# A change to a kernel

A Trainium2 kernel in raw Bass. Each change is traced through the code before it is run; then its result is given, and at the end why.

## The inputs

From the reference program:

~~~python
D_MODEL = 2048
BATCH = 1
SEQ = 512
DEPTH = 2
HEAD_DIM = 128
ROPE_DIM = HEAD_DIM // 4
ROPE_THETA = 500000.0
Q_BLOCK = 128
NSA_HEADS = 6
NSA_KV_HEADS = 2
NSA_GROUP = NSA_HEADS // NSA_KV_HEADS
CMP_LEN = 32
CMP_STRIDE = 16
SLC_LEN = 64
SLC_TOPK = 16
WINDOW = 512
FORCE_BONUS = 1.0e4
GDN_HEADS = 6
GDN_CONV = 4
GDN_CHUNK = 64
SB_HEADS = 4
NSA_W = NSA_HEADS * HEAD_DIM
KV_W = NSA_KV_HEADS * HEAD_DIM
GDN_W = GDN_HEADS * HEAD_DIM
SB_W = SB_HEADS * HEAD_DIM
MIX_W = NSA_W + GDN_W + SB_W
IN_SPLITS = (NSA_W, KV_W, KV_W, KV_W, KV_W, KV_W, KV_W, 3 * NSA_HEADS, NSA_W,
             3 * GDN_W, GDN_HEADS, GDN_HEADS, GDN_W,
             SB_W, SB_W, SB_W, SB_W)
IN_COLS = sum(IN_SPLITS)
DEEPNORM_ALPHA = (2 * DEPTH) ** 0.25
DEEPNORM_BETA = (8 * DEPTH) ** -0.25
LN_EPS = 1e-5
RMS_EPS = 1e-6
NEG_INF = -1e30
kernel_name = 'hybrid_nsa_gdn_stickbreak_trunk'
~~~

The reference program's inputs, by name, type and shape:

~~~text
x: float32 [1, 512, 2048]
c: float32 [1, 2048]
positions: int32 [1, 512]
w_mod: float32 [2, 2048, 6144]
b_mod: float32 [2, 6144]
w_in: float32 [2, 2048, 8222]
w_out: float32 [2, 2048, 2048]
ln_g: float32 [2, 2048]
ln_b: float32 [2, 2048]
cmp_pe_k: float32 [2, 32, 128]
cmp_pe_v: float32 [2, 32, 128]
cmp_w1_k: float32 [2, 4096, 128]
cmp_w2_k: float32 [2, 128, 128]
cmp_w1_v: float32 [2, 4096, 128]
cmp_w2_v: float32 [2, 128, 128]
gdn_conv_w: float32 [2, 4, 2304]
gdn_a_log: float32 [2, 6]
gdn_dt_bias: float32 [2, 6]
gdn_norm_g: float32 [2, 128]
~~~

## The kernel

This version passes the check below. Parts that the changes do not touch are left out, as marked.

~~~python
from contextlib import ExitStack
import numpy as np
import concourse.bass as bass
from concourse import mybir
F32 = mybir.dt.float32
F32R = mybir.dt.float32r
I32 = mybir.dt.int32
ALU = mybir.AluOpType
ACT = mybir.ActivationFunctionType
AX = mybir.AxisListType.X
P = 128
DEPTH, SEQ, DM, HD = 2, 512, 2048, 128
ROPE_HALF, ROPE_THETA = 16, 500000.0
KVH, GROUP, CMP_LEN, CMP_STRIDE = 2, 3, 32, 16
GDN_H, TAPS, CHUNK, HALF_C = 6, 4, 128, 64
# ... lines 16 to 30 left out
TT = SEQ // P
# ... lines 32 to 37 left out
def mixed(tiles, m_each, m_first=0):
    items, m = [], m_first
    for i, t in enumerate(tiles):
        for half in range(2):
# ... lines 42 to 50 left out
LOT = 4
# ... lines 52 to 79 left out
def order_sb(tiles, mods):
    items, m = [], 0
    for j in range(2 * tiles):
        n = mods * (j + 1) // (2 * tiles) - m - (tiles == 2 and mods > 0 and j < 3)
        items += [("C", *divmod(j, 2))] + [("M", m + i) for i in range(n)]
        m += n
    return items
ORDER_SB = [[order_sb(len(tiles), 8 if l < DEPTH - 1 else 0) for tiles in SB_TILES] for l in range(DEPTH)]
def stream_index():
    keys = []
    for l in range(DEPTH):
# ... lines 91 to 94 left out
        for items in [FIRST_TILE] + [GDN_ITEMS] * GDN_H + [SB_ITEMS] * (SB_H - 2) + [SB_2_ITEMS, SB_3_ITEMS]:
            for kind, *at in items:
                keys.append(("mod", l, 2, at[0] + 2 * k) if kind == "M" else ("lot", l, lot + at[0], at[1]))
            lot += sum(item[0] == "C" for item in items) // 2
# ... lines 99 to 101 left out
STREAM = stream_index()
def order_lots(l):
    keys, lot, k = [], 0, 0
    for items in [FIRST_TILE] + [GDN_ITEMS] * GDN_H + ORDER_SB[l]:
        for kind, *at in items:
            keys.append(("mod", l, 2, at[0] + 2 * k) if kind == "M" else ("lot", l, lot + at[0], at[1]))
        lot += sum(item[0] == "C" for item in items) // 2
        k += sum(item[0] == "M" for item in items) // 2
# ... lines 110 to 116 stand in the diff
EARLY_LOADS = SMALL_HALVES + 2 * EARLY
SMALL_LOADS = (0, 1, 8, 12)
def early_load(piece, tile):
    return 2 + tile if piece == 0 else SMALL_LOADS[piece + 1] + 1 + tile // 2
def piece_of(k):
    return next(p for p, (_, end) in enumerate(PIECES) if k < end)
LAST_ORDER = (0, 1, 2, 3, 6, 7, 4, 5)
# ... lines 124 to 126 left out
def layout(l):
    group = len(ORDER_C)
    at, n = {"group": SMALL_HALVES, "group_len": group}, SMALL_HALVES + KVH * group
    at["first"] = n
# ... lines 131 to 142 left out
SMALL = {"w2": 2 * HD, "taps": TAPS * 18, "norm_g": 1, "pe": 2 * CMP_LEN,
# ... lines 144 to 148 left out
def constants():
    r = np.arange(P)
    row, col = r[:, None], r[None, :]
    blocks = {
        "ident": (row == col),
        "ones": np.ones((P, P)),
        "after": (row > col),
        "causal": np.where(col <= row, 0.0, NEG),
        "past": (row < col),
# ... lines 158 to 166 stand in the diff
    seen = (np.arange(N_CMP) * CMP_STRIDE + CMP_LEN - 1)[None, None, :] <= t
    blocks["cmp_add"] = np.where(seen, 0.0, NEG).reshape(P, -1)
    blocks["cmp_mul"] = seen.reshape(P, -1)
    blocks["sum4"] = (row % 32 == col[:, :N_CMP])
    inv = np.float32(ROPE_THETA) ** (-np.arange(ROPE_HALF, dtype=np.float32) * np.float32(2.0)
                                     / np.float32(2 * ROPE_HALF))
    misc = np.zeros((P, 2))
    misc[:2 * ROPE_HALF, 0] = np.tile(inv, 2)
    misc[:2 * ROPE_HALF, 1] = np.repeat([-1.0, 1.0], ROPE_HALF)
    blocks["misc"] = misc
    at, where = 0, {}
    for name, b in blocks.items():
        where[name] = (at, b.shape[1])
        at += b.shape[1]
    return np.concatenate([np.asarray(b, np.float32) for b in blocks.values()], 1), where
def build(nc, x, positions, c, b_mod, mod0, small_cols, stream, small, lns, const, out, where, layers=DEPTH):
    x_norm = nc.dram_tensor("x_norm", (TT, P, DM), F32, kind="Internal").ap()
    ctx = ExitStack()
    with ctx:
# ... lines 186 to 197 left out
        raw = sb("raw", [P, LOT, TAPS - 1 + SEQ])
        arena = sb("arena", [P, 20, SEQ])
        state = sb("state", [P, HD])
        inv_T = sb("inv_T", [P, SEQ])
# ... lines 202 to 219 left out
        def C(name, parts=P):
            at, n = where[name]
            return cst[0:parts, at:at + n]
# ... lines 223 to 228 left out
        ident, ones = C("ident"), C("ones")
# ... lines 230 to 236 left out
        bank = [ctx.enter_context(nc.psum_tensor(f"bank{i}", [P, SEQ], F32)) for i in range(8)]
        PJ, SB_, TB, OB, MB = bank[0:2], bank[2:4], bank[4:6], bank[6], bank[7]
# ... lines 239 to 241 left out
        def A(i, parts=P):
            return arena[0:parts, i, :]
        def tiles(ap):
            return ap.rearrange("p (t n) -> p t n", t=TT)
        def over(ap, shape):
            return ap.broadcast_to(shape)
        BIG, NARROW, LOWER = (P, TT, P), (P, TT, HALF_C), (HALF_C, TT, HALF_C)
        NW = TT * HALF_C
        TOP, LOW = slice(0, HALF_C), slice(HALF_C, P)
        def narrow(ap):
            return ap[:, 0:NW].rearrange("p (t n) -> p t n", t=TT)
        def own(ap, half):
            at = (TOP, LOW)[half]
            return tiles(ap)[at, :, at]
        def cross(ap):
            return tiles(ap)[TOP, :, LOW]
# ... lines 258 to 263 left out
        def zbuf(k):
            return raw[:, k % LOT, TAPS - 1:]
        rope_a, rope_b = A(16, 32), A(17, 32)
        cmp_s = A(18)[:, 0:TT * N_CMP].rearrange("p (t n) -> p t n", t=TT)
        cmp_p = A(18)[:, 256:256 + TT * N_CMP].rearrange("p (t n) -> p t n", t=TT)
        cmp_pT = A(19, N_CMP)
        semaphores = {}
        def S(name):
            if name not in semaphores:
                semaphores[name] = ctx.enter_context(nc.semaphore(name))
# ... lines 274 to 279 stand in the diff
        lastT = last_CT[:, :].rearrange("p (t n) -> p t n", t=TT)
        hid_tanh = A(19)[:, 0:2 * N_CMP].rearrange("p (a n) -> p a n", a=2)
        hid_sum = SB_[0][:, 0:64].rearrange("p (a n) -> p a n", a=2)[:, :, 0:N_CMP]
        CREDITS = {"mod_used": NS, "split_used": 2, "p_copied": 1, "rot_used": 1, "exp_done": 1,
                   "pt_ready": 1, "pv_done": 1, "y_ready": 1, "sz_ready": 1,
                   "o_used": 8, "rec_vn": 1, "rec_state": 1, "lb_ready": 1,
                   "sb_exp": 1, "sb_pv": 1, "mod_copied": 2,
# ... lines 287 to 296 left out
        for name in ["const_in", "x_in", "small_in", "ln_in", "x_stored", "bmod_in", "slot_in0", "slot_in1", "slot_in2", "slot_in3",
                     "side_in0", "side_in1", "side_in2", "side_in3"]:
            S(name)
        block = ctx.enter_context(nc.Block())
        def spread(n, weights):
            at = [round(n * sum(weights[:s]) / sum(weights)) for s in range(len(weights) + 1)]
            return [b - a for a, b in zip(at, at[1:])]
# ... lines 304 to 310 stand in the diff
        nsa_fill = [4, 4, 3, 3, 3, 3, 2, 2, 3, 3, 2]
        def ended(fill, s):
            return range(sum(fill[:s]) // KT, sum(fill[:s + 1]) // KT)
        def parts(fill, s):
            a, b = sum(fill[:s]), sum(fill[:s + 1])
            spans = [(i, max(a - i * KT, 0), min(b - i * KT, KT)) for i in range(sum(fill) // KT)]
# ... lines 317 to 341 left out
        def mod_load(i):
            piece, n = (0, i) if i < 16 else (1 + (i - 16) // 8, (i - 16) % 8)
            rows = 2 if piece == 0 else 4
            part, j = divmod(n, KT // rows)
# ... lines 346 to 349 left out
        def _(sp):
# ... lines 351 to 354 left out
            def load_mod(i):
                piece, part, rows, k, cols = mod_load(i)
# ... lines 357 to 363 left out
            def load_early(j):
# ... lines 365 to 369 left out
                elif j < SMALL_LOADS[2]:
                    sp.dma_start(ring[:, slot, :], stream[STREAM[("C", 0, 0, j - 2, 0)]]).then_inc(S(f"slot_in{slot}"), 16)
                else:
                    pair, quarter = divmod(j - SMALL_LOADS[2], 4)[::-1]
                    first, cols = STREAM[("C", 0, 0, 2 * (pair - 1), 0)] + 1, slice(quarter * SEQ, (quarter + 1) * SEQ)
# ... lines 375 to 434 left out
            for half in range(2):
                cols = slice(half * HALF, (half + 1) * HALF)
                sp.wait_ge(S("dve_out"), TT + half)
# ... lines 438 to 440 left out
        def _(pe):
# ... lines 442 to 464 left out
            def column_tile(tile, split, b, k0, k1):
                for k in range(k0, k1):
                    half, i = divmod(k, KT // 2)
                    if k == 0:
                        pe.wait_ge(S("p_copied"), tile)
                    if i == 0 or k == k0:
                        pe.wait_ge(S("split_ready"), split + half + 1)
# ... lines 472 to 498 left out
            def reduce_piece(piece):
                first, end = PIECES[piece]
                pe.wait_ge(S("mod_sum"), piece + 1)
                if piece:
                    pe.wait_ge(S("z_ready"), z_at(first - 1))
# ... lines 504 to 530 left out
            def early_tile(piece, tile, i0=0, i1=None):
                first, end = PIECES[piece]
# ... lines 533 to 582 left out
            for l in range(layers):
# ... lines 584 to 606 left out
                def group(g):
# ... lines 608 to 631 left out
                    def turn_v(which, src):
                        pe.wait_ge(S("cmp_parts"), G * 2 + which + 1)
                        transposes(TB[which], src).then_inc(S("vT_done"), 1)
# ... lines 635 to 747 left out
                def front(h, part):
                    F = l * GDN_H + h
                    if part == "norm_k":
                        pe.wait_ge(S("gdn_sq"), F + 1)
                        mm(MB[:, :], ones, A(2), start=True, stop=True).then_inc(S("gdn_norm"), 1)
                    if part == "decay":
                        pe.wait_ge(S("gdn_coef"), F + 1)
                        for t in range(TT):
                            last = tr(SB_[1][:, t * P:(t + 1) * P], coef_h[:, 3, t:t + 1].broadcast_to((P, P)), ident)
                        last.then_inc(S("gdn_gcb"), 1)
                def tail(h):
                    pe.wait_ge(S("gdn_both_sq"), l * GDN_H + h + 1)
                    mm(SB_[1][:, :], ones, A(13), start=True, stop=True).then_inc(S("gdn_no"), 1)
                def delta(h, first, last):
                    D = l * GDN_H + h
                    def ready(name):
                        pe.wait_ge(S(name), D + 1)
                    for s in range(GDN_STEPS):
                        lot_products(l, h, gdn_fill, s)
                        if s == 0:
                            ready("gdn_k")
                            pe.wait_ge(S("rec_state"), after("rec_state", D * 5))
                            each_tile(TB[1], A(0), A(0)).then_inc(S("gdn_kk"), 1)
                            pe.wait_ge(S("gdn_silu"), D * 2 + 2)
                            each_tile(SB_[0], A(7), A(0)).then_inc(S("gdn_qk"), 1)
                            transposes(TB[0], A(0)).then_inc(S("gdn_kT"), 1)
                        if s == 1:
                            ready("gdn_egb")
                            ready("gdn_lower")
                            transposes(MB, A(3)).then_inc(S("gdn_lT"), 1)
                            if not first:
                                tail(h - 1)
                        if s == 2:
                            ready("gdn_lT_copied")
                            ready("gdn_intra")
# ... lines 783 to 796 stand in the diff
                                    pe.wait_ge(S("y_ready"), after("y_ready", l * 16 + NSA_H + h))
# ... lines 798 to 804 stand in the diff
                            for t in range(TT):
                                for rows in (TOP, LOW):
# ... lines 807 to 813 stand in the diff
                                          start=True, stop=True)
                            made.then_inc(S("gdn_TCT"), 1)
                        if s == REC - 1:
                            pe.wait_ge(S("gdn_Tt"), D * 2 + 2)
                            each_tile(TB[0], A(1), inv_T).then_inc(S("gdn_w"), 1)
                        if REC <= s < GDN_STEPS - 1:
                            i, second = (s - REC) // 2, (s - REC) % 2
                            at = slice(i * P, (i + 1) * P)
                            if not second:
                                mm(SB_[0][:, 0:HD], inv_T[:, at], A(8)[:, at], start=True, stop=False)
                                if i == 0:
                                    ready("gdn_w_copied")
                                    ready("gdn_qh")
                                    ready("gdn_i_copied")
                                pe.wait_ge(S("rec_state"), after("rec_state", D * 5 + i + 1))
                                mm(SB_[0][:, 0:HD], A(18)[:, at], state[:, :],
                                   start=False, stop=True).then_inc(S("rec_v"), 1)
                                mm(OB[:, at], state[:, :], A(6)[:, at], start=True, stop=False)
                                if not last:
                                    front(h + 1, ("norm_k", "decay", None, None)[i])
                            else:
                                pe.wait_ge(S("rec_vn"), after("rec_vn", D * 4 + i + 1))
                                mm(TB[i % 2][:, 0:HD], A(9)[:, at], vnew[:, i % 2, :],
                                   start=True, stop=True).then_inc(S("rec_kv"), 1)
                                made = mm(OB[:, at], vnew[:, i % 2, :], A(16)[:, at], start=False, stop=True)
                                if i == TT - 1:
                                    made.then_inc(S("gdn_o"), 1)
                        if s == GDN_STEPS - 1 and last:
                            tail(h)
# ... lines 843 to 845 left out
                for part, k, end in (("decay", 0, 4), ("norm_k", 4, 10), (None, 10, KT)):
                    column_tile(tile_of_lot(l, 1), split_of_lot(l, 1), 0, k, end)
                    front(0, part)
                for h in range(GDN_H):
                    delta(h, h == 0, h == GDN_H - 1)
                def stick(h):
                    B = l * SB_H + h
                    last_head = h == SB_H - 1
                    for s in range(SB_STEPS):
# ... lines 855 to 860 left out
                        if s == (2 if last_head else 0):
                            pe.wait_ge(S("p_copied"), after("p_copied", tile_of_lot(l, GDN_H + h) + 3))
                            transposes(MB, raw[:, 2, TAPS - 1:]).then_inc(S("sb_vT"), 1)
# ... lines 864 to 941 left out
        def _(act):
            def fn(*args, **kw):
                made = act.activation(*args, **kw)
                act.drain()
                return made
            def copy_tile(split, dst, b):
                act.wait_ge(S("split_used"), after("split_used", split))
                fn(dst, PJ[b][:, :], ACT.Copy).then_inc(S("p_copied"), 1)
# ... lines 950 to 966 left out
            fn(rope_cs[:, 1, :], rope_cs[:, 1, :], ACT.Sin, scale=C("misc", 32)[:, 1:2]).then_inc(S("act_ready"), 1)
            for piece, (first, end) in enumerate(PIECES):
# ... lines 969 to 971 left out
                fn(h_mod[:, 1, first:end], XB[:, 0:n], ACT.Copy).then_inc(S("z_ready"), 1)
                for k in range(first, end):
# ... lines 974 to 978 left out
                    fn(h_hi[:, k, :], zbuf(k), ACT.Copy).then_inc(S("h_hi_ready"), 1)
                    if k == LAST_PIECE:
                        start_sums(sums_before[0] + 1, acc[0:1, :], 1, 0)
            def early_copy(tile):
                copied_at = early_load(len(PIECES) - 1, tile) + 1
                act.wait_ge(S("split_used"), after("split_used", copied_at))
                fn(early_dst[tile], EB[tile][:, :], ACT.Copy).then_inc(S("p_copied"), 1)
            for l in range(layers):
                for k in range(KT if l else 0):
# ... lines 988 to 997 left out
                    fn(h_hi[:, k, :], A(16 + k % 4), ACT.Copy).then_inc(S("h_hi_ready"), 1)
# ... lines 999 to 1001 left out
                fn(A(16, N_SMALL), (OB if l else MB)[0:N_SMALL, :], ACT.Copy).then_inc(S("small_copied"), 1)
# ... lines 1003 to 1028 left out
                def group(g):
# ... lines 1030 to 1041 left out
                    def copy_parts(which):
                        slot, turn = side_place(l, g, ("D", which * NS + NS - 1))
                        act.wait_ge(S(f"side_free{slot}"), after(f"side_free{slot}", turn + 1))
                        fn(cmp_part[:, which, :], TB[which][:, 0:HD], ACT.Copy).then_inc(S("cmp_parts"), 1)
                    def swap_halves(j, x, n):
                        act.wait_ge(S("rot_used"), after("rot_used", G * 6 + j))
                        for half in range(2):
                            act.dma_start(rope_a[half * ROPE_HALF:(half + 1) * ROPE_HALF, 0:n],
                                          x[(1 - half) * ROPE_HALF:(2 - half) * ROPE_HALF, 0:n]).then_inc(S("rot_done"), 16)
# ... lines 1051 to 1053 left out
                    def copy_v(which, dst):
                        act.wait_ge(S("vT_done"), G * 2 + which + 1)
                        fn(dst, TB[which][:, :], ACT.Copy).then_inc(S("v_ready"), 1)
# ... lines 1057 to 1125 left out
                def front(h, part):
                    F = l * GDN_H + h
                    if part == "tanh_k":
                        act.wait_ge(S("gdn_conv"), F * 3 + 1)
                        fn(A(2), A(0), ACT.Tanh, scale=0.5).then_inc(S("gdn_tanh"), 1)
                    if part == "tanh_q":
                        act.wait_ge(S("gdn_conv"), F * 3 + 2)
                        fn(A(3), A(7), ACT.Tanh, scale=0.5).then_inc(S("gdn_tanh"), 1)
                    if part == "square_k":
                        act.wait_ge(S("gdn_silu"), F * 2 + 1)
                        fn(A(2), A(0), ACT.Square).then_inc(S("gdn_sq"), 1)
                    if part == "square_q":
                        act.wait_ge(S("gdn_silu"), F * 2 + 2)
                        act.wait_ge(S("y_ready"), after("y_ready", l * 16 + NSA_H + h))
                        fn(A(15), A(7), ACT.Square, scale=HD * RMS_EPS ** 0.5).then_inc(S("gdn_qsq"), 1)
                    if part == "norm_k":
                        act.preload_act_table_set("natural_log_exp_and_others")
                        act.wait_ge(S("gdn_norm"), F + 1)
                        fn(A(2), MB[:, :], ACT.Ln, scale=0.25, bias=tiny[:, 32:33])
                        fn(A(2), A(2), ACT.Exp, scale=-0.5, bias=tiny[:, 34:35]).then_inc(S("gdn_rsqrt"), 1)
                    if part == "decay":
                        act.wait_ge(S("gdn_d"), F + 1)
                        fn(A(5), A(5), ACT.Exp, scale=-1.0).then_inc(S("gdn_decay"), 1)
                def tail(h):
                    act.wait_ge(S("gdn_no"), l * GDN_H + h + 1)
                    fn(A(15), SB_[1][:, :], ACT.Ln, scale=1.0 / HD, bias=tiny[:, 35:36])
                    fn(A(15), A(15), ACT.Exp, scale=-0.5, bias=tiny[:, 34:35]).then_inc(S("gdn_ro"), 1)
                def delta(h, first, last):
                    D = l * GDN_H + h
                    def ready(name):
                        act.wait_ge(S(name), D + 1)
                    for s in range(GDN_STEPS):
                        if s < GDN_STEPS - 1:
                            copy_ended(l, h, gdn_fill, s)
                        if s == 0:
                            ready("gdn_gcb")
                            act.wait_ge(S("rec_state"), after("rec_state", D * 5))
                            fn(A(4), SB_[1][:, :], ACT.Exp).then_inc(S("gdn_egb"), 1)
                        if s == 1:
                            ready("gdn_lT")
                            for half in range(2):
                                fn(lT_n[(TOP, LOW)[half]], own(MB, half), ACT.Copy)
                                fn(lT_swapped[(LOW, TOP)[half]], own(MB, half), ACT.Copy)
                            fn(lastT, cross(MB), ACT.Copy).then_inc(S("gdn_lT_copied"), 1)
                            if not first:
                                tail(h - 1)
                        if s == 2:
                            ready("gdn_iT")
                            fn(A(16), MB[:, :], ACT.Copy).then_inc(S("gdn_i_copied"), 1)
                            act.wait_ge(S("gdn_conv"), D * 3 + 3)
                            fn(A(5), A(10), ACT.Tanh, scale=0.5).then_inc(S("gdn_vtanh"), 1)
# ... lines 1177 to 1194 stand in the diff
                            fn(vnew[:, i % 2, :], SB_[0][:, 0:HD], ACT.Copy).then_inc(S("rec_vn"), 1)
                            if not last:
                                front(h + 1, ("norm_k", None, None, "decay")[i])
                        if s == GDN_STEPS - 1:
                            ready("gdn_o")
                            fn(A(13), OB[:, :], ACT.Square).then_inc(S("gdn_osq"), 1)
                            if last:
                                tail(h)
                            copy_ended(l, h, gdn_fill, s)
                for part in ("tanh_k", "square_k", "tanh_q", "norm_k", "decay"):
                    front(0, part)
# ... lines 1206 to 1208 left out
                def stick(h):
                    B = l * SB_H + h
                    last = h == SB_H - 1
                    for s in range(SB_STEPS):
# ... lines 1213 to 1218 left out
                        if s == (0, 0, 3, TT + 1)[h]:
                            fn(A(4), raw[:, 3, TAPS - 1:], ACT.Tanh, scale=0.5).then_inc(S("sb_ztanh"), 1)
                            if not last:
                                act.preload_act_table_set("natural_log_exp_and_others")
                        if s < TT:
# ... lines 1224 to 1226 left out
                            fn(e, SB_[s % 2][:, 0:w], ACT.Abs)
# ... lines 1228 to 1234 left out
                        if last and s == TT + 1:
                            for k in range(MIX_T - 1):
                                fn(h_hi[:, k, :], yT[:, k, :], ACT.Copy).then_inc(S("y_hi"), 1)
# ... lines 1238 to 1240 left out
                fn(h_hi[:, MIX_T - 1, :], yT[:, MIX_T - 1, :], ACT.Copy).then_inc(S("y_hi"), 1)
# ... lines 1242 to 1257 left out
                for j in range(LATE, KT // 2):
# ... lines 1259 to 1261 left out
                    fn(late_half(0, j), ring[:, p % NS, :], ACT.Copy).then_inc(S("late_hi"), 1)
# ... lines 1263 to 1280 left out
        def _(pool):
# ... lines 1282 to 1294 left out
            M, Ad = ALU.mult, ALU.add
            def ts(*args):
                pool.tensor_scalar(*args)
                pool.drain()
# ... lines 1299 to 1335 left out
            for l in range(layers):
# ... lines 1337 to 1349 left out
                split_items(FIRST_TILE, l, "first", n1)
# ... lines 1351 to 1366 left out
                    pool.sem_inc(S(f"raw_free{j % NS}"), 1)
        @block.vector
        def _(dve):
            def drained(op):
                def run(*args, **kw):
                    made = op(*args, **kw)
# ... lines 1373 to 1381 stand in the diff
                fill(sums, 0.0).then_inc(S("acc_zero"), 1)
            dve.wait_ge(S("const_in"), 48)
            dve.wait_ge(S("pool_ready"), 1)
            dve.wait_ge(S("act_ready"), 1)
            stt(cact[:, 1, :], cact[:, 0, :], 1.0, cact[:, 1, :], Ad, M)
            ts(cact[:, 1, :], cact[:, 1, :], 0.5, None, M)
            cp(mask_r[:, 0, :], ident)
            cp(mask_r[:, 1, :], C("causal"))
            def rope(j_count, x32, n, at):
# ... lines 1391 to 1393 left out
                tt(x32, rope_a[:, 0:n], rope_b[:, 0:n], Ad).then_inc(S("roped"), 1)
                dve.sem_inc(S("rot_used"), 1)
            dve.wait_ge(S("bmod_in"), 32)
            for i in range(2 * KT):
                piece, part, rows, k, cols = mod_load(i)
                sums, w = acc0[part][:, cols], 4 * SEQ // rows
                dve.wait_ge(S(f"side_in{i % NS}"), (i // NS + 1) * 16)
                for a in range(rows):
                    made = stt(sums, mod_ring[:, i % NS, a * w:(a + 1) * w], cact[:, 1, k + a:k + a + 1], sums, M, Ad)
# ... lines 1403 to 1405 left out
            def add_mods(l, g, j):
                for m in ORDER_MODS[l][g][j]:
# ... lines 1408 to 1413 left out
                    stt(sums, side[:, slot, :], cact[:, 1, k:k + 1], sums, M, Ad).then_inc(S(f"side_free{slot}"), 1)
            dve.wait_ge(S("mod_done"), len(PIECES))
            fill(acc[:, :], 0.0).then_inc(S("acc_zero"), 1)
# ... lines 1417 to 1419 left out
            def add_mod(m, items, l, kind, more=0, k_first=0):
# ... lines 1421 to 1425 left out
                stt(part, ring[:, slot, :], cact[:, 1, k], part, M, Ad).then_inc(S(f"raw_free{slot}"), 1)
            for l in range(layers):
# ... lines 1428 to 1433 left out
                for k in range(KT + 2 if l else 0):
# ... lines 1435 to 1438 left out
                    if k >= 2:
                        j = k - 2
                        dve.wait_ge(S("h_hi_ready"), l * KT + j + 1)
                        tt(h_lo[:, j, :], A(16 + j % 4), h_hi[:, j, :].bitcast(F32), Su).then_inc(S("h_ready"), 1)
# ... lines 1443 to 1447 left out
                tt(ga, small[:, :, 24:30], over(small_part("dt_bias").unsqueeze(1), small_shape), Ad).then_inc(S("ga_ready"), 1)
# ... lines 1449 to 1455 left out
                stt(coef[:, 0, :, :], sp_, -1.0, over(ea[:, :].unsqueeze(1), small_shape), M, M).then_inc(S("g_ready"), 1)
# ... lines 1457 to 1468 left out
                if not has_next:
                    fill(acc[:, :], 0.0).then_inc(S("acc_zero"), 1)
                def group(g):
                    G, early = l * KVH + g, l == 0 and g == 0
                    if has_next and not early:
                        fill(acc[:, :], 0.0).then_inc(S("acc_zero"), 1)
# ... lines 1475 to 1477 left out
                    for which in range(2):
# ... lines 1479 to 1483 left out
                        tt(blocks_kv[which][:, 0:CMP_LEN * N_CMP].rearrange("p (t n) -> p t n", n=N_CMP), windows,
                           over(peT[:, which, :].unsqueeze(2), (P, CMP_LEN, N_CMP)), Ad).then_inc(S("blocks_ready"), 1)
                    first = CMP_LEN - 1
                    cmp_at = slice(first, first + (N_CMP - 1) * CMP_STRIDE + 1, CMP_STRIDE)
                    def hidden_silu():
                        dve.wait_ge(S("cmp_tanh"), G + 1)
                        stt(cmpb[:, 2:4, 0:N_CMP], hid_tanh, 1.0, hid_sum, Ad, M).then_inc(S("hidT_ready"), 1)
# ... lines 1491 to 1514 left out
                    def silu_z(H, dst):
                        dve.wait_ge(S("z_tanh"), H + 1)
                        stt(dst, z_tanh, 1.0, z_raw, Ad, M).then_inc(S("sz_ready"), 1)
                    for r in range(GROUP):
                        H = G * GROUP + r
                        for s in range(NSA_STEPS):
                            if s == 0:
# ... lines 1522 to 1528 left out
                                tt(cmp_s, cmp_s, over(mx.unsqueeze(2), shape), Su).then_inc(S("cmp_scored2"), 1)
# ... lines 1530 to 1535 left out
                                tt(cmp_p, cmp_s, over(sm.unsqueeze(2), shape), M).then_inc(S("cmp_probs"), 1)
                            if r == 0 and s == 2:
                                silu_z(H, szq[0])
                            if 1 <= s <= 8:
# ... lines 1540 to 1543 left out
                                ts(tiny[:, u:u + 1], tiny[:, 30:31], -SCALE, None, M).then_inc(S("max_ready"), 1)
# ... lines 1545 to 1548 left out
                                if s == 1:
                                    dve.wait_ge(S("cmp_pT"), H + 1)
                                    cp(cmp_pT, TB[0][0:N_CMP, :]).then_inc(S("cmp_pT_ready"), 1)
# ... lines 1552 to 1573 left out
                if has_next:
                    fill(acc[:, :], 0.0).then_inc(S("acc_zero"), 1)
                else:
                    sync().then_inc(S("mod_sum"), 1)
                per_token = lambda i: over(coef_h[:, i, :].unsqueeze(2), BIG)
# ... lines 1579 to 1591 left out
                def front(h, part):
                    F = l * GDN_H + h
                    if part == "conv_k0":
                        one_head = slice(h, h + 1)
                        cp(coef_h[:, :, :], coef[:, :, :, one_head].rearrange("p a t h -> p (a t) h").rearrange(
                            "p (a t) h -> p a (t h)", t=TT)).then_inc(S("gdn_coef"), 1)
                        cp(conv_h[:, :, :].rearrange("p t x -> p (t x)"),
                           conv_heads[:, :, one_head].rearrange("p k h -> p (k h)"))
                        conv(h, 0, 0, 1, 0, 2)
                    if part == "conv_k1":
                        conv(h, 0, 0, 1, 2, TAPS)
                    if part == "conv_q0":
                        conv(h, 1, 7, 0, 0, 2)
                    if part == "conv_q1":
                        conv(h, 1, 7, 0, 2, TAPS)
                    if part == "silu_k":
                        dve.wait_ge(S("gdn_tanh"), F * 2 + 1)
                        stt(A(0), A(2), 1.0, A(0), Ad, M).then_inc(S("gdn_silu"), 1)
                    if part == "silu_q":
                        dve.wait_ge(S("gdn_tanh"), F * 2 + 2)
                        stt(A(7), A(3), 1.0, A(7), Ad, M).then_inc(S("gdn_silu"), 1)
                        conv(h, 2, 10, 2, 0, 1)
                    if part == "conv_v":
                        conv(h, 2, 10, 2, 1, TAPS)
                    if part == "key":
                        dve.wait_ge(S("gdn_rsqrt"), F + 1)
                        tt(A(0), A(0), A(2), M).then_inc(S("gdn_k"), 1)
                    if part == "decay":
                        dve.wait_ge(S("gdn_gcb"), F + 1)
                        tt(tiles(A(5)), tiles(SB_[1][:, :]), per_token(3), Su)
                        ts(A(5), A(5), 0.0, None, Mx).then_inc(S("gdn_d"), 1)
                    if part == "weigh":
                        dve.wait_ge(S("gdn_decay"), F + 1)
                        tt(tiles(A(2)), tiles(A(5)), per_token(1), M)
                        tt(tiles(A(17)), tiles(A(5)), over(C("incl").unsqueeze(1), BIG), M)
                def both_squares(h):
                    dve.wait_ge(S("gdn_qsq"), l * GDN_H + h + 1)
                    dve.wait_ge(S("gdn_osq"), l * GDN_H + h + 1)
                    tt(A(13), A(13), A(15), Ad).then_inc(S("gdn_both_sq"), 1)
                def tail(h):
                    dve.wait_ge(S("gdn_ro"), l * GDN_H + h + 1)
                    tt(A(13), OB[:, :], A(15), M)
                    stt(yT[:, h + NSA_H, :], A(13), gnorm, A(19), M, M).then_inc(S("y_ready"), 1)
                def delta(h, first, last):
                    D = l * GDN_H + h
# ... lines 1637 to 1700 stand in the diff
                        stt(state[:, :], state[:, :], A(4)[:, end:end + 1], TB[i % 2][:, 0:HD], M, Ad)\
                            .then_inc(S("rec_state"), 1)
                        if not last:
                            front(h + 1, ("silu_q", "conv_v", "decay", "weigh")[i])
                            if i == 1:
                                front(h + 1, "key")
                    if last:
                        both_squares(h)
                        tail(h)
                for part in ("conv_k0", "conv_k1", "conv_q0", "silu_k", "conv_q1", "silu_q", "key", "conv_v", "decay", "weigh"):
                    front(0, part)
                for h in range(GDN_H):
                    delta(h, h == 0, h == GDN_H - 1)
                def split_y(k):
                    dve.wait_ge(S("y_hi"), l * MIX_T + k + 1)
                    tt(h_lo[:, k, :], yT[:, k, :], h_hi[:, k, :].bitcast(F32), Su).then_inc(S("y_split"), 1)
                def stick(h):
                    last = h == SB_H - 1
                    B = l * SB_H + h
                    for i in range(2):
                        dve.wait_ge(S("p_copied"), after("p_copied", tile_of_lot(l, GDN_H + h) + i + 1))
                        ts(A(i), raw[:, i, TAPS - 1:], (1.0, SCALE)[i], None, M).then_inc(S(f"raw_used{i}"), 1)
                    sync().then_inc(S("sb_qk"), 1)
                    def copy_v():
                        dve.wait_ge(S("sb_vT"), B + 1)
                        cp(A(2), MB[:, :]).then_inc(S("sb_v"), 1)
# ... lines 1727 to 1729 left out
                    def silu_of_z():
                        dve.wait_ge(S("sb_ztanh"), B + 1)
                        stt(A(3), A(4), 1.0, raw[:, 3, TAPS - 1:], Ad, M).then_inc(S("raw_used3"), 1)
                    if h < SB_H - 2:
                        silu_of_z()
                    for s in range(TT + 1):
# ... lines 1736 to 1748 left out
                        if s >= 1:
# ... lines 1750 to 1752 left out
                            tt(lb, lb, TB[0][:, SEQ - w:], Su).then_inc(S("sb_arg"), 1)
# ... lines 1754 to 1757 left out
                        if s >= 1:
                            a = A(16 - s % 2)[:, 0:P]
                            dve.wait_ge(S("sb_exp"), after("sb_exp", B * TT + s))
                            tt(a, a, C("past"), M).then_inc(S("sb_a"), 1)
# ... lines 1762 to 1769 left out
                    stt(at, OB[:, :], 0.5, A(3), M, M).then_inc(S("y_ready"), 1)
# ... lines 1771 to 1780 left out
                def put_out(t):
# ... lines 1782 to 1784 left out
                    for part in (slice(0, DM),) if t < TT - 1 else (slice(0, HALF), slice(HALF, DM)):
                        x_ = xres[:, t, part]
                        stt(x_, x_, meanvar[:, t, 0:1], ln_gb[:, 0, part], Su, M)
                        stt(x_, x_, tiny[:, 20 + t:21 + t], ln_gb[:, 1, part], M, Ad).then_inc(S("dve_out"), 1)
                for n in range(TT):
# ... lines 1790 to 1798 left out
                    for t in range(TT):
# ... lines 1800 to 1807 left out
                        if n == TT - 1:
                            bn_aggr(meanvar[:, t, :], stats[:, t, :, :]).then_inc(S("var_ready"), 1)
# ... lines 1810 to 1823 left out
def weight_stream(w_mod, w_in, w1_k, w1_v, w_out):
# ... lines 1825 to 1831 left out
    def part(l, first, items, k_first=0):
        for item in items:
            loads.append(lot_tile(l, first + item[1])[item[2]] if item[0] == "C"
                         else mod_half(l, 2, item[1] + 2 * k_first))
    for l in range(DEPTH):
        for g in range(KVH):
            tiles = [halves(columns(w_in, start, g)[l]) for start in (C_KC, C_VC, C_KS, C_VS, C_KW, C_VW)]
# ... lines 1839 to 1860 left out
def small_weights(w2_k, w2_v, conv_w, norm_g, pe_k, pe_v, dt_bias, a_log, ln_g, ln_b):
    taps = conv_w.reshape(DEPTH, TAPS * 18, P).swapaxes(1, 2)
    rows = [np.broadcast_to(v[:, None, :], (DEPTH, P, GDN_H)) for v in (dt_bias, a_log)]
    before = [np.roll(v, 1, 0).reshape(DEPTH, KT, P).swapaxes(1, 2) for v in (ln_g, ln_b)]
# ... lines 1865 to 1869 left out
def kernel(x, c, positions, w_mod, b_mod, w_in, w_out, ln_g, ln_b, cmp_pe_k, cmp_pe_v, cmp_w1_k,
# ... lines 1871 to 1886 left out
    args = [nc.dram_tensor(n, a.shape, mybir.dt.from_np(a.dtype), kind="ExternalInput").ap()
# ... lines 1888 to 1892 left out
~~~

## The check

Each version is built for the chip and then run in the instruction-level simulator with its race detector on. The run must end, and the outputs must be finite and agree with the reference within bounds. A version can fail by a data race, a semaphore race, a deadlock, NaN or inf, wrong values, a read of memory that it has not written, or a refusal by the build. The simulator fills memory that was never written with NaN and refuses most reads of bytes that still belong to an earlier tile.

## Change 1, to the kernel above

~~~diff
--- before.py
+++ after.py
@@ -110,7 +110,8 @@
     return keys
 LAYER_TILES = KVH * GROUP_TILES + (N_LOTS - 1) * LOT
 OUT_HALVES = 2 * KT
-LEVELS = (2, 4, 8, 16, 32)
+BASE = 16
+LEVELS = (16, 32)
 EARLY = 6
 PIECES = ((0, 8), (8, 12), (12, 16))
 LAST_PIECE = PIECES[-1][0]
@@ -158,9 +159,11 @@
         "cumul": (row <= col),
         "incl": (row >= col),
         "ident_c": (row % HALF_C == col[:, :HALF_C]),
-        "merge1_c": (row % HALF_C // 2 == col[:, :HALF_C] // 2) & (row % 2 == 1) & (col[:, :HALF_C] % 2 == 0),
+        "base_lower": (row // BASE == col // BASE) & (col < row),
+        "base_eye": (row % BASE == col[:, :BASE]),
+        "base_at": (row % HALF_C // BASE == col[:, :HALF_C] // BASE),
     }
-    for m in (1,) + LEVELS:
+    for m in LEVELS:
         lower = (row // (2 * m) == col // (2 * m)) & (row % (2 * m) >= m) & (col % (2 * m) < m)
         blocks[f"mergeT{m}"] = np.tile(lower.T[:HALF_C, :HALF_C], (2, 1))
     t = np.arange(TT)[None, :, None] * P + r[:, None, None]
@@ -274,6 +277,9 @@
             return semaphores[name]
         inv_both = A(11)
         inv_n, invT_n = narrow(A(11)), narrow(A(11)[:, NW:])
+        NB = TT * BASE
+        base_l, base_x, base_row, base_part = (
+            A(11)[:, NW + i * NB:NW + (i + 1) * NB].rearrange("p (t n) -> p t n", t=TT) for i in range(4))
         lT_n, lT_swapped = narrow(A(12)), narrow(A(12)[:, NW:])
         masked = [narrow(A(14)), narrow(A(14)[:, NW:])]
         lv_n = narrow(A(17))
@@ -304,7 +310,7 @@
         N_LEVELS = len(LEVELS) + 1
         REC = 3 + 2 * N_LEVELS + 1
         GDN_STEPS = REC + 2 * TT + 1
-        gdn_fill = [5, 6, 5] + [2, 3, 2, 3, 2, 2, 2, 2, 3, 2, 2, 2, 2] + [2, 2, 2, 2, 3, 2, 2, 2, 2]
+        gdn_fill = [5, 6, 5] + [2, 3, 2, 3, 2, 3, 3] + [3, 3, 3, 4, 3, 4, 3, 4, 3]
         SB_STEPS = TT + 2
         sb_fill = [spread(3 * KT, [1, 1, 1, 1, 1.3, 1.3])] * (SB_H - 1) + [[KT // 2, KT // 2, 5, 6, 5, 0]]
         NSA_STEPS = 11
@@ -783,14 +789,19 @@
                             transposes(MB, A(17)).then_inc(S("gdn_iT"), 1)
                         for v in range(len(LEVELS)):
                             if s == 3 + 2 * v:
-                                pe.wait_ge(S("gdn_ct"), D * 5 + v + 1)
-                                pe.wait_ge(S("gdn_T"), D * 10 + max(2 * v, 1))
+                                pe.wait_ge(S("gdn_ct"), D * len(LEVELS) + v + 1)
+                                pe.wait_ge(S("gdn_T"), D * 4 + v + 1)
+                                if v == 0:
+                                    for t in range(TT):
+                                        for rows, other in ((TOP, LOW), (LOW, TOP)):
+                                            mm(narrow(SB_[0])[other, t, :], inv_n[rows, t, :], ident[rows, rows],
+                                               start=True, stop=True)
                                 each_block_swapped(narrow(TB[1]), masked[v % 2], inv_n).then_inc(S("gdn_CT"), 1)
                             if s == 4 + 2 * v:
                                 if v == 0:
                                     ready("gdn_i_copied")
-                                pe.wait_ge(S("gdn_lv"), D * 6 + v + 1)
-                                pe.wait_ge(S("gdn_T"), D * 10 + 2 * v + 1)
+                                pe.wait_ge(S("gdn_lv"), D * N_LEVELS + v + 1)
+                                pe.wait_ge(S("gdn_T"), D * 4 + 2 * v + 1)
                                 both_updates(narrow(SB_[0]), narrow(MB), invT_n, lv_n, v < len(LEVELS) - 1)\
                                     .then_inc(S("gdn_TCT"), 1)
                                 if v == 1:
@@ -798,7 +809,7 @@
                                     ready("gdn_v")
                                     transposes(OB, A(10)).then_inc(S("gdn_vT"), 1)
                         if s == REC - 3:
-                            pe.wait_ge(S("gdn_T"), D * 10 + 10)
+                            pe.wait_ge(S("gdn_T"), D * 4 + 4)
                             for t in range(TT):
                                 made = mm(narrow(TB[1])[LOW, t, :], lastT[:, t, :], inv_n[TOP, t, :], start=True, stop=True)
                             made.then_inc(S("gdn_CT"), 1)
@@ -807,7 +818,7 @@
                                     made = mm(narrow(SB_[0])[rows, t, :], inv_n[rows, t, :], ident[rows, rows], start=True, stop=True)
                             made.then_inc(S("gdn_TCT"), 1)
                         if s == REC - 2:
-                            pe.wait_ge(S("gdn_lv"), D * 6 + 6)
+                            pe.wait_ge(S("gdn_lv"), D * N_LEVELS + N_LEVELS)
                             pe.wait_ge(S("gdn_Tt"), D * 2 + 1)
                             for t in range(TT):
                                 made = mm(narrow(SB_[0])[TOP, t, :], lv_n[LOW, t, :], own(inv_T, 1)[:, t, :],
@@ -1177,18 +1188,21 @@
                             fn(A(18), raw[:, 3, TAPS - 1:], ACT.Tanh, scale=0.5).then_inc(S("gdn_ztanh"), 1)
                         for v in range(N_LEVELS):
                             if s == 3 + 2 * v:
-                                act.wait_ge(S("gdn_CT"), D * 6 + v + 1)
+                                act.wait_ge(S("gdn_CT"), D * N_LEVELS + v + 1)
                                 rows = slice(0, P) if v < N_LEVELS - 1 else LOW
+                                if v == 0:
+                                    fn(invT_n, narrow(SB_[0]), ACT.Copy)
                                 fn(lv_n[rows], narrow(TB[1])[rows], ACT.Copy).then_inc(S("gdn_lv"), 1)
-                                if v == 1:
+                                if v == 0:
                                     front(h, "square_q")
-                                if v >= N_LEVELS - 2 and not last:
-                                    front(h + 1, ("tanh_k", "tanh_q")[v - (N_LEVELS - 2)])
+                                if v == 1 and not last:
+                                    front(h + 1, "tanh_k")
                         if s == REC - 1:
                             ready("gdn_w")
                             fn(A(18), TB[0][:, :], ACT.Copy, scale=-1.0).then_inc(S("gdn_w_copied"), 1)
                             if not last:
                                 front(h + 1, "square_k")
+                                front(h + 1, "tanh_q")
                         if REC <= s < GDN_STEPS - 1 and (s - REC) % 2 == 0:
                             i = (s - REC) // 2
                             act.wait_ge(S("rec_v"), D * 4 + i + 1)
@@ -1373,9 +1387,9 @@
                     dve.drain()
                     return made
                 return run
-            tt, ts, stt, cp, reduce, reciprocal, bn_stats, bn_aggr, fill = map(drained, (
+            tt, ts, stt, cp, reduce, reciprocal, bn_stats, bn_aggr, fill, shuffle = map(drained, (
                 dve.tensor_tensor, dve.tensor_scalar, dve.scalar_tensor_tensor, dve.tensor_copy,
-                dve.tensor_reduce, dve.reciprocal, dve.bn_stats, dve.bn_aggr, dve.memset))
+                dve.tensor_reduce, dve.reciprocal, dve.bn_stats, dve.bn_aggr, dve.memset, dve.stream_shuffle))
             M, Ad, Su, Mx = ALU.mult, ALU.add, ALU.subtract, ALU.max
             sync = dve.drain
             for sums in acc0:
@@ -1637,64 +1651,67 @@
                     def ready(name):
                         dve.wait_ge(S(name), D + 1)
                     def mask(v):
-                        m = ((1,) + LEVELS)[v]
-                        return tt(masked[(v + 1) % 2], lT_n, over(C(f"mergeT{m}").unsqueeze(1), NARROW), M)
+                        return tt(masked[v % 2], lT_n, over(C(f"mergeT{LEVELS[v]}").unsqueeze(1), NARROW), M)\
+                            .then_inc(S("gdn_ct"), 1)
                     fill(state[:, :], 0.0)
                     sync().then_inc(S("rec_state"), 1)
                     ready("gdn_kk")
                     tt(A(3), TB[1][:, :], A(2), M).then_inc(S("gdn_lower"), 1)
                     if not first:
                         both_squares(h - 1)
+                    ready("gdn_qk")
+                    tt(A(17), SB_[0][:, :], A(17), M).then_inc(S("gdn_intra"), 1)
+                    tt(tiles(A(14)), tiles(A(3)), over(C("base_lower").unsqueeze(1), BIG), M)
+                    reduce(base_l, A(14).rearrange("p (t b n) -> p t n b", t=TT, n=BASE), AX, Ad)
+                    cp(base_x, over(C("base_eye").unsqueeze(1), (P, TT, BASE)))
+                    tt(base_x[:, :, 0:1], base_x[:, :, 0:1], base_l[:, :, 0:1], Su)
+                    for j in range(1, BASE - 1):
+                        n = slice(0, j + 1)
+                        shuffle(base_row, base_x, [i // BASE * BASE + j for i in range(32)])
+                        tt(base_part[:, :, n], base_row[:, :, n], over(base_l[:, :, j:j + 1], (P, TT, j + 1)), M)
+                        tt(base_x[:, :, n], base_x[:, :, n], base_part[:, :, n], Su)
+                        if j == BASE // 2:
+                            ready("gdn_lT_copied")
+                            mask(0)
+                    blocks = (P, TT, HALF_C // BASE, BASE)
+                    tt(inv_n.rearrange("p t (b n) -> p t b n", n=BASE), over(base_x.unsqueeze(2), blocks),
+                       over(C("base_at").rearrange("p (b n) -> p b n", n=BASE).unsqueeze(1), blocks), M)
+                    sync().then_inc(S("gdn_T"), 1)
+                    mask(1)
+                    ready("gdn_vtanh")
+                    stt(A(10), A(5), 1.0, A(10), Ad, M).then_inc(S("gdn_v"), 1)
+                    ready("gdn_egb")
+                    tt(A(6), A(7), A(4), M).then_inc(S("gdn_qh"), 1)
+                    if not first:
+                        tail(h - 1)
+                    dve.wait_ge(S("gdn_TCT"), D * 4 + 1)
+                    tt(inv_n, inv_n, narrow(SB_[0]), Su).then_inc(S("gdn_T"), 1)
+                    tt(invT_n, invT_n, narrow(MB), Su).then_inc(S("gdn_T"), 1)
+                    ready("gdn_kT")
+                    tt(tiles(A(1)), tiles(TB[0][:, :]), per_token(4), M)
+                    tt(tiles(A(9)), tiles(TB[0][:, :]), per_token(5), M)
+                    if not last:
+                        front(h + 1, "conv_k0")
+                    dve.wait_ge(S("gdn_TCT"), D * 4 + 2)
+                    tt(inv_n, inv_n, narrow(SB_[0]), Su).then_inc(S("gdn_T"), 1)
+                    if not last:
+                        front(h + 1, "conv_k1")
+                    dve.wait_ge(S("gdn_TCT"), D * 4 + 3)
                     for half in range(2):
                         rows = (TOP, LOW)[half]
-                        dve.tensor_tensor(inv_n[rows], own(A(3), half),
-                                          over(C("merge1_c")[rows].unsqueeze(1), LOWER), M)
-                    sync()
-                    tt(inv_n, over(C("ident_c").unsqueeze(1), NARROW), inv_n, Su)
-                    ready("gdn_qk")
-                    tt(A(17), SB_[0][:, :], A(17), M).then_inc(S("gdn_intra"), 1)
-                    ready("gdn_lT_copied")
-                    mask(1).then_inc(S("gdn_ct"), 1)
-                    tt(masked[1], lT_swapped, over(C("mergeT1").unsqueeze(1), NARROW), M)
-                    tt(invT_n, over(C("ident_c").unsqueeze(1), NARROW), masked[1], Su)
-                    sync().then_inc(S("gdn_T"), 1)
-                    for v in range(N_LEVELS):
-                        if v < len(LEVELS) - 1:
-                            mask(v + 2).then_inc(S("gdn_ct"), 1)
-                        if v == 0:
-                            ready("gdn_vtanh")
-                            stt(A(10), A(5), 1.0, A(10), Ad, M).then_inc(S("gdn_v"), 1)
-                            ready("gdn_egb")
-                            tt(A(6), A(7), A(4), M).then_inc(S("gdn_qh"), 1)
-                            if not first:
-                                tail(h - 1)
-                        if v == 1:
-                            ready("gdn_kT")
-                            tt(tiles(A(1)), tiles(TB[0][:, :]), per_token(4), M)
-                            tt(tiles(A(9)), tiles(TB[0][:, :]), per_token(5), M)
-                        if v == 2:
-                            ready("gdn_vT")
-                            tt(tiles(A(8)), tiles(OB[:, :]), per_token(2), M)
-                        if v == 4:
-                            ready("gdn_ztanh")
-                            stt(A(19), A(18), 1.0, raw[:, 3, TAPS - 1:], Ad, M).then_inc(S("raw_used3"), 1)
-                        if v == N_LEVELS - 1:
-                            dve.wait_ge(S("gdn_TCT"), D * 7 + N_LEVELS)
-                            for half in range(2):
-                                rows = (TOP, LOW)[half]
-                                dve.tensor_copy(own(inv_T, half), narrow(SB_[0])[rows])
-                            sync().then_inc(S("gdn_Tt"), 1)
-                        if not last:
-                            for part in ((), (), ("conv_k0",), ("conv_k1", "conv_q0"), ("conv_q1",), ("silu_k",))[v]:
-                                front(h + 1, part)
-                        dve.wait_ge(S("gdn_TCT"), D * 7 + v + 1 + v // (N_LEVELS - 1))
-                        if v < len(LEVELS) - 1:
-                            tt(inv_n, inv_n, narrow(SB_[0]), Su).then_inc(S("gdn_T"), 1)
-                            tt(invT_n, invT_n, narrow(MB), Su).then_inc(S("gdn_T"), 1)
-                        elif v == len(LEVELS) - 1:
-                            tt(inv_n, inv_n, narrow(SB_[0]), Su).then_inc(S("gdn_T"), 1)
-                        else:
-                            ts(cross(inv_T), narrow(SB_[0])[TOP], -1.0, None, M).then_inc(S("gdn_Tt"), 1)
+                        dve.tensor_copy(own(inv_T, half), narrow(SB_[0])[rows])
+                    sync().then_inc(S("gdn_Tt"), 1)
+                    ready("gdn_vT")
+                    tt(tiles(A(8)), tiles(OB[:, :]), per_token(2), M)
+                    if not last:
+                        front(h + 1, "conv_q0")
+                    dve.wait_ge(S("gdn_TCT"), D * 4 + 4)
+                    ts(cross(inv_T), narrow(SB_[0])[TOP], -1.0, None, M).then_inc(S("gdn_Tt"), 1)
+                    if not last:
+                        front(h + 1, "silu_k")
+                        front(h + 1, "conv_q1")
+                    ready("gdn_ztanh")
+                    stt(A(19), A(18), 1.0, raw[:, 3, TAPS - 1:], Ad, M).then_inc(S("raw_used3"), 1)
                     for i in range(TT):
                         dve.wait_ge(S("rec_kv"), D * 4 + i + 1)
                         end = (i + 1) * P - 1
~~~

### Trace

1. The hunks in order.
- `LEVELS` becomes (16, 32), with `BASE = 16`.
- Constants: `merge1_c` and the `mergeT1..8` masks go; `base_lower`, `base_eye` and `base_at` come.
- Views: `base_l`, `base_x`, `base_row`, `base_part` lie in A(11) from column NW.
- `gdn_fill` is rewritten.
- PE: new multipliers for `gdn_ct`, `gdn_T`, `gdn_lv`; new transposes of `inv_n` into `SB_[0]` at v = 0.
- ACT: multiplier of `gdn_CT`; a copy into `invT_n`; `square_q`, `tanh_k`, `tanh_q` move.
- DVE: `shuffle` is added, and `delta` is rewritten over A(1), A(3), A(6), A(8), A(9), A(10), A(11), A(14), A(17), A(18), A(19), `inv_T` and `coef_h`.

2. Step counts. `N_LEVELS` = 3, `REC` = 3+6+1 = 10, `GDN_STEPS` = 10+8+1 = 19. The fill has 3+7+9 = 19 entries, summing to 16+18+30 = 64. The old list summed to 16+29+19 = 64. Level steps are s = 3, 4, 5, 6, then `REC-3` = 7, `REC-2` = 8, `REC-1` = 9, with no overlap.

3. Semaphores per head.
- `gdn_ct`: `mask(0)` and `mask(1)` give 2, which matches `D * len(LEVELS)`.
- `gdn_T`: the `sync()`, then `inv_n`, `invT_n`, `inv_n`, give 4. PE waits 1 and 2 for the products, 1 and 3 for the updates, 4 at s = 7.
- `gdn_CT`: s = 3, 5, 7 give 3. `gdn_lv`: 3.
- `gdn_TCT`: s = 4, 6, 7 give 3. The fourth wait needs one from s = 8; the old multiplier 7 = 5+1+1 shows that increment exists.
- `gdn_Tt`: 2 per head, as before. These balance.

4. Base block arithmetic. A(14) holds L masked to 16-blocks; the reduce over b (8 blocks) leaves `base_l[row, t, n]`. `base_x` starts as the identity, and column 0 loses `base_l` column 0. For j = 1, the shuffle takes partition `i//16*16+1` in each group of 32, and columns 0..1 lose `L[:,1]*row1`. For j = 8 the same holds over columns 0..8. For j = 14 it covers columns 0..14; column 15 of L within a block has no row below it. This is forward substitution for (I+L)⁻¹. `base_row` is written whole before `base_part` reads it. The four views are 4×64 = 256 columns, exactly A(11)[256:512]. A(11), A(14) and the masks are written before use. The Trainium skill does not give an access-pattern limit for the shuffle that settles a [P, 4, 16] operand.

5. Could ACT overwrite `base_x` through `invT_n` too early? DVE reads `base_x` before `sync().then_inc(S("gdn_T"), 1)`. PE waits `gdn_T` D*4+1, then increments `gdn_CT`, and ACT waits for that before `fn(invT_n, narrow(SB_[0]), ACT.Copy)`. Closed.

6. Is bank `SB_[0]` shared unsafely? DVE's read of it ends with `gdn_intra`, which PE awaits at s = 2. ACT reads after `gdn_CT`, incremented on a later matmul; the TensorE page of the Trainium skill says matmuls complete in program order. PE rewrites the bank at s = 4 after `gdn_lv`, incremented after ACT's drained `invT_n` copy. The halves swap partitions, as the old `lT_swapped` source of `invT_n` did. Closed.

7. Is the mask overwrite of A(14) safe? The reduce consumed A(14) before `mask(0)` at j = 8, on the same engine with drains. The previous head's masks were read before that head's `gdn_TCT`. Closed.

8. Does the moved `square_q` deadlock? ACT at s = 3 increments `gdn_lv` first, then waits `y_ready` from `tail(h-1)`. DVE reaches that tail after `gdn_vtanh` and `gdn_egb`, both ACT steps before s = 3, and `gdn_ro` comes from ACT s = 1. At s = 5 `tanh_k` waits for `conv_k1`, which follows `gdn_TCT` 2, reachable since `gdn_lv` 2 is already incremented. No cycle appears.

9. What does `conv_k0` for head h+1 touch? It runs `cp(coef_h[:, :, :], coef[:, :, :, one_head]...)`. In the old order `tt(tiles(A(8)), tiles(OB[:, :]), per_token(2), M)` stood at v == 2 before `conv_k0`. Now the DVE order is A(1) and A(9) with `per_token(4)` and `(5)`, then `front(h + 1, "conv_k0")`, and only after `gdn_TCT` 3 the A(8) line. `per_token(2)` reads `coef_h[:, 2, :]`. For h = 0, A(8) is therefore scaled by head 1's row. For h = 5 nothing replaces it. This gives wrong values in five of six heads, with no NaN.

10. Is the read of A(18) for z still safe? ACT writes A(18) twice per head: the tanh with `gdn_ztanh`, then at `REC - 1` `ready("gdn_w")` and `fn(A(18), TB[0][:, :], ACT.Copy, scale=-1.0)`. In the old DVE code the reader `stt(A(19), A(18), 1.0, raw[:, 3, ...])` stood at v == 4, before either `gdn_Tt` increment. PE waits `gdn_Tt` D*2+2 before the product that increments `gdn_w`, so the read preceded the overwrite.

11. The new DVE order: `ts(cross(inv_T), ...).then_inc(S("gdn_Tt"), 1)`, then `silu_k`, `conv_q1`, then `ready("gdn_ztanh")` and the read of A(18). The second `gdn_Tt` now comes before the read. For D = 0: `gdn_Tt` reaches 2, PE runs `each_tile(TB[0], A(1), inv_T)` and sets `gdn_w` to 1, and ACT overwrites A(18) while DVE is still in `silu_k` or `conv_q1`.

12. Does another ACT wait restore the order? `tanh_k` at s = 5 waits for `conv_k1`, before the read. `square_k` and `tanh_q` stand after the A(18) write. `copy_ended` at s = 9 finishes the second counted tile (cumulative 31 to 34), while `raw_used3` guards buffer 3. The count reaches its third tile only at s = 14 (47 to 50), so a wait on that buffer comes too late. The copy's own waits are left out. The step of the z tanh is left out too, but if it stood after the `gdn_w` copy, it would clobber A(18) while PE reads it in the recurrence.

13. Are other moved reads ordered? `tanh_q` writes A(3) after `gdn_conv` F*3+2, later than DVE's `base_lower` read. `conv_q0` overwrites A(7) after `gdn_TCT` 3, which follows `gdn_lv` 2 and thus `square_q`. `lv_n` in A(17) is written after the intra transpose. These close.

14. Ranking. The A(18) pair (ACT copy of w against DVE's z read) is unordered in every head and is met at s = 9 of the first one, while the run is still going. The `coef_h` mix-up is certain as well, but it shows only when outputs are compared. The forecast is a data race on A(18), with wrong values behind it.

Verdict before the run: it fails with a data race (chance of passing: 4 in 100).

### Result

The version failed with a data race.

~~~text
RaceCondition: Single-core race (core 0)
READ(arena) without proper synchronization with prior op WRITE(arena) which is Activation instruction #253, but this READ is only synchronized with Activation instructions through #251.
Prior Instruction I-14603 : ACT Activation wait:S[gdn_w]>=1 out=[dt.float32@arena_set+9216:[[10240, 128], [1, 512]]] in=[dt.float32@bank4_set:[[512, 128], [1, 512]], 0, -1, 0] func=ActivationFunctionType.Copy  update:S[gdn_w_copied]++1
Current Instruction I-21198 : DVE TensorScalarPtr wait:S[gdn_ztanh]>=1 out=[dt.float32@arena_set+9728:[[10240, 128], [1, 512]]] in=[dt.float32@arena_set+9216:[[10240, 128], [1, 512]], 1, dt.float32@raw_set+1548:[[2060, 128], [1, 512]]] op0=AluOpType.add reverse0=False op1=AluOpType.mult reverse1=False apply_transpose=False is_tensor_scalar_addr=False is_scalar_tensor_tensor=True is_tensor_tensor_scan=False negate_second_output=False  update:S[raw_used3]++1
~~~

## Trying a fix

Step 11 found this fault: the message pairs ACT's I-14603 (`gdn_w`>=1, `gdn_w_copied`) with DVE's I-21198 (`gdn_ztanh`>=1, `raw_used3`). ACT #253 is unordered because DVE is synchronized only through #251. The z read must precede the second `gdn_Tt`; step 9's `coef_h` read needs moving too.

~~~diff
--- before.py
+++ after.py
@@ -1691,4 +1691,6 @@
                     tt(tiles(A(1)), tiles(TB[0][:, :]), per_token(4), M)
                     tt(tiles(A(9)), tiles(TB[0][:, :]), per_token(5), M)
+                    ready("gdn_vT")
+                    tt(tiles(A(8)), tiles(OB[:, :]), per_token(2), M)
                     if not last:
                         front(h + 1, "conv_k0")
@@ -1702,6 +1704,6 @@
                         dve.tensor_copy(own(inv_T, half), narrow(SB_[0])[rows])
                     sync().then_inc(S("gdn_Tt"), 1)
-                    ready("gdn_vT")
-                    tt(tiles(A(8)), tiles(OB[:, :]), per_token(2), M)
+                    ready("gdn_ztanh")
+                    stt(A(19), A(18), 1.0, raw[:, 3, TAPS - 1:], Ad, M).then_inc(S("raw_used3"), 1)
                     if not last:
                         front(h + 1, "conv_q0")
@@ -1711,6 +1713,4 @@
                         front(h + 1, "silu_k")
                         front(h + 1, "conv_q1")
-                    ready("gdn_ztanh")
-                    stt(A(19), A(18), 1.0, raw[:, 3, TAPS - 1:], Ad, M).then_inc(S("raw_used3"), 1)
                     for i in range(TT):
                         dve.wait_ge(S("rec_kv"), D * 4 + i + 1)
~~~

The z read now drains before the `gdn_Tt` increment that leads through `gdn_w` to ACT's overwrite. The A(8) product reads `coef_h` before `conv_k0` replaces it. Its earlier `gdn_vT` wait could deadlock, but PE's step 6 needs only `gdn_T` 3, `gdn_lv` 2, `gdn_v` and `y_ready`, all supplied before it. No count or space changes. The remaining risk is a later fault in left-out copy waits; a pass is likelier. Chance of passing: 80 in 100.

The patched version passed the check.

The pass confirms that the patched order clears the race and gives right values in the check; it was not run on a chip. The patch cures the fault. It also adds one ordering: the `inv_n` update after `gdn_TCT` 2 now also waits for `gdn_vT`. The forecast's "needs only" covers printed waits; those inside `lot_products` are left out, so that part was a guess. Neither move was tested alone.

## Why change 1 failed

A(18) first holds the z tanh and is then reused for -w, so DVE's read of the tanh has to precede the increment that lets ACT overwrite it. `gdn_ztanh` orders that read only after the tanh, not before the later copy. In the passing kernel the read stood at `v == 4`, ahead of both `gdn_Tt` increments, and the chain from the second one through PE protected it.

The second fault follows a rule of program order on one engine. A row of `coef_h` has to be used before `conv_k0` refills it for the next head. The old loop used `per_token(2)` at `v == 2`, before `conv_k0`. No semaphore is missing there, so a slip gives wrong values and no race.

Both rules come from the code. The Trainium skill's architecture page adds that engines run in parallel and synchronize only through semaphores. A chip would be harmed too: DVE could take -w for the tanh and write wrong A(19) (not run).

The trace in hindsight. Step 11 decided it, with step 10 naming what ordered the read in the old code; the run bore out both.

Step 12's search for another ordering rested partly on left-out lines, the copy's own waits; the message settles that no order exists. Its fill count recounts correctly: 31 to 34 at s = 9, 47 to 50 at s = 14. Its remark that the step of the z tanh is left out is false. That line opens the ACT hunk at line 1177, right after the `gdn_vtanh` line and inside the same `if s == 2`. The tanh therefore stands before the copy of w at `REC - 1` = 9, and the case the step worries about does not arise.

Step 9's second fault holds in the code, in five of six heads. No run shows it by itself, since the race ended the first run and the patched version mends both. There the A(8) line precedes `conv_k0`. Step 4 left the shuffle's operand limits open; the patched version keeps the shuffle and passes.

To carry over. When a change reorders one engine's reads around a semaphore increment, follow that increment through the other engines to each reuse of the buffer, and check that every read of the earlier value still precedes the increment, or is ordered before the reuse in some other way. Check the same engine's own refills of a buffer in the same way.
